# A change to a kernel

A Trainium2 kernel in raw Bass for eight cores. Each change is traced through the code before it is run; then its result is given, and at the end why.

## The inputs

From the reference program:

~~~python
D_MODEL = 1024
BATCH = 1
SEQ = 512
DEPTH = 2
N_A_LAYERS = DEPTH // 2
CONV_WIDTH = 3
PATTERNS = ((128, 1), (512, 4), (2048, 16))
N_GROUPS = len(PATTERNS)
H_G = 8
HEAD_DIM = 64
D_FF = 4 * D_MODEL
EPS = 1e-5
ALIBI_MAX_BIAS = 8.0
NEG_INF = -1e30
kernel_name = 'yoco_shortconv_dilated_attn_trunk'
_drawn_inputs = setup_inputs
def setup_inputs(seed: int = 0) -> dict:
    key = jax.random.key(seed)
    ks = jax.random.split(key, 14)
    n_a = N_A_LAYERS
    n_b = DEPTH - N_A_LAYERS
    qw = N_GROUPS * H_G * HEAD_DIM
    f32 = jnp.float32
    nrm = lambda k, shape: jax.random.normal(k, shape, f32)
    return {
        'x': nrm(ks[0], (BATCH, SEQ, D_MODEL)),
        'norm_mix': 1.0 + 0.05 * nrm(ks[1], (DEPTH, D_MODEL)),
        'norm_mlp': 1.0 + 0.05 * nrm(ks[2], (DEPTH, D_MODEL)),
        'w_a_in': nrm(ks[3], (n_a, D_MODEL, 3 * D_MODEL)) * D_MODEL ** -0.5,
        'conv_w': nrm(ks[4], (n_a, CONV_WIDTH, D_MODEL)) * CONV_WIDTH ** -0.5,
        'w_a_out': nrm(ks[5], (n_a, D_MODEL, D_MODEL)) * D_MODEL ** -0.5,
        'norm_kv': 1.0 + 0.05 * nrm(ks[6], (D_MODEL,)),
        'w_kv': nrm(ks[7], (D_MODEL, 2 * qw)) * D_MODEL ** -0.5,
        'w_q': nrm(ks[8], (n_b, D_MODEL, qw)) * D_MODEL ** -0.5,
        'w_o': nrm(ks[9], (n_b, H_G * HEAD_DIM, D_MODEL)) * (H_G * HEAD_DIM) ** -0.5,
        'w_up': nrm(ks[10], (DEPTH, D_MODEL, D_FF)) * D_MODEL ** -0.5,
        'w_down': nrm(ks[11], (DEPTH, D_FF, D_MODEL)) * (0.5 * D_FF ** -0.5),
        'norm_final': 1.0 + 0.05 * nrm(ks[12], (D_MODEL,)),
    }
def setup_inputs(seed=0):
    import zlib
    import numpy as np
    out = dict(_drawn_inputs(seed))
    spreads = {}
    factors = {'norm_kv': 4.213}
    for name, (base, spread) in spreads.items():
        noise = np.random.default_rng([zlib.crc32(name.encode()), seed]).standard_normal(out[name].shape)
        drawn = base * np.exp(spread * noise) if base else spread * noise
        out[name] = __import__('jax').numpy.asarray(drawn.astype(out[name].dtype))
    for name, factor in factors.items():
        out[name] = (out[name] * factor).astype(out[name].dtype)
    return out
~~~

## The kernel

This version passes the check below. Parts that the changes do not touch are left out, as marked.

~~~python
from contextlib import ExitStack
import concourse.bass as bass
from concourse import mybir
F32 = mybir.dt.float32
F32R = mybir.dt.float32r
ALU = mybir.AluOpType
ACT = mybir.ActivationFunctionType
AX = mybir.AxisListType
P = 128
SEQ = 512
D = 1024
KC = D // P
FF = 4 * D
FC = FF // P
N_GROUPS, H_G, HEAD = 3, 8, 64
WIDTH = H_G * HEAD
PAIRS = H_G // 2
DILATIONS = (1, 4, 16)
CLASSES = 4
EPS = 1e-5
MASKED = 2.0 ** 126
N_CORES = 8
WINDOW, FAR, HALO = 256, 64, 2
MAIN = WINDOW + FAR
COLS = MAIN + 2 * FAR + HALO
STRIP = WINDOW // CLASSES
PITCH = (COLS + 15) // 16 * 16
ZONE = 2 * STRIP
# ... lines 29 to 31 left out
FAR_KEYS = FAR + ZONE
SCORES = 2 * FAR_KEYS + NEAR_KEYS
SCORES0 = (2 * FAR_KEYS, 0, FAR_KEYS)
BLOCKS = SCORES // P
PANEL = KC * P
RAW_RING = 12
LOOK = 4
HI_RING = LOOK + 2
HALF = PANEL // 2
# ... lines 41 to 44 left out
TILE_PANELS = KC // 2
Q_P0 = DOWN0 + FC
N_Q = N_GROUPS * TILE_PANELS
K_P0 = Q_P0 + N_Q
N_K = PAIRS * N_GROUPS
V_P0 = K_P0 + N_K
N_V = N_GROUPS * TILE_PANELS
WO0 = V_P0 + N_V
# ... lines 53 to 55 left out
N_PANELS = DOWN1 + FC
H_PLACES, XQ_PLACES = KC * COLS // PANEL, 2 * KC * ZONE // PANEL
H_PLACES_FROM = Q_P0 + RAW_RING + N_Q // 2 + 2
XQ_PLACES_FROM = K_P0 + RAW_RING + H_PLACES
MORE_PLACES = {H_PLACES_FROM: range(RAW_RING, RAW_RING + H_PLACES),
               XQ_PLACES_FROM: range(RAW_RING + H_PLACES, RAW_RING + H_PLACES + XQ_PLACES)}
PLACES = RAW_RING + H_PLACES + XQ_PLACES
SPLIT_END = 4
OUT_ENDS = (0, D // 4, 5 * D // 8, D)
OUT_PIECES = tuple(slice(begin, end) for begin, end in zip(OUT_ENDS, OUT_ENDS[1:]))
BANKS = 4
U_IN = 0
U_OUT = U_IN + 3 * KC
U_UP0 = U_OUT + KC
U_DOWN0 = U_UP0 + FC
U_Q = U_DOWN0 + KC
U_K = U_Q + N_GROUPS
U_V = U_K + N_K
U_PV = U_V + 2 * N_GROUPS
U_UP1 = U_PV + PAIRS
U_DOWN1 = U_UP1 + UP1_TILES
EARLY = 2
WARM_UP = 12
X_POOL = KC - 3
AHEAD = HI_RING + 1
MIX0, GMLP0, GKV, MIX1, GMLP1 = (n * KC for n in range(5))
TAPS = 5 * KC
SLOPES = TAPS + 3 * KC
EPSC = SLOPES + H_G
N_CONST = EPSC + 1
STAT_WIDTHS = (COLS, MAIN)
STAT_TILES = (0, P, NEAR0, NEAR0 + P, Q0)
SPREAD_TILES = (0, 1, 3)
STAT_COLS = len(STAT_TILES)
Q_STAT = STAT_TILES.index(Q0)
ALL, TOP, BOTTOM = slice(0, P), slice(0, STRIP), slice(STRIP, P)
V_GROUPS = (1, 2, 0)
V_TILES = (((0, ALL, 0), (P, TOP, 1)), ((Q0, BOTTOM, 1), (0, ALL, 2)), ((NEAR0, ALL, 3), (NEAR0 + P, ALL, 4)))
V_STRIPS = ((0, 1), (1, 0))
P_RING = 4
SQUARES_AT, SPREAD_AT = 3, 8
FIRST_SCORES, PAIR_EVERY, TURN_AFTER = N_GROUPS, 5, 3
def scores_at(t):
    pair, rest = divmod(t - FIRST_SCORES, PAIR_EVERY)
    return pair if rest == 0 and 0 <= pair < PAIRS else None
def turn_at(t):
    pair, rest = divmod(t - FIRST_SCORES, PAIR_EVERY)
    return 2 * pair + rest - TURN_AFTER if rest >= TURN_AFTER and 0 <= pair < PAIRS else None
def panel_places():
    free, users, places = list(range(RAW_RING)), {}, []
    for p in range(N_PANELS):
        free = [*MORE_PLACES.get(p, ()), *free]
        place = free.pop(0)
        free.append(place)
        users.setdefault(place, []).append(p)
        places.append((place, users[place][-2] if len(users[place]) > 1 else None, len(users[place])))
    return places
class Steps:
    def __init__(self):
        self.n = 0
    def add(self):
        self.n += 1
        return 1
def yoco_core(nc, x_t, weights, consts, dist, gain_final, ident, out_q):
    ctx = ExitStack()
    with ctx:
        base = (nc.sbuf_base + 63) // 64 * 64
        ctx.enter_context(nc.sbuf_tensor("slab", [P, (nc.sbuf_usable_end - base - 128) // 4], F32))
        end = nc.sbuf_usable_end - 64
        def place(name, shape, dt, offset):
            size = 4
            for n in shape:
                size *= n
            after = offset + (size + 31) // 32 * 32
            assert after <= end, (name, after - end)
            return nc.alloc_sbuf_tensor_at(name, [P, *shape], dtype=dt, offset=offset), after
# ... lines 132 to 180 left out
        idn, at = place("idn", [P], F32, at)
# ... lines 182 to 188 left out
        o_hi, at = place("o_hi", [PAIRS, ZONE], F32R, at)
        o_lo, at = place("o_lo", [PAIRS, ZONE], F32R, at)
# ... lines 191 to 209 left out
        assert at <= dist_area
        h1_t, at = place("h1_t", [D], F32, dist_area)
        assert at <= strip_area
        gfin, at = place("gfin", [D], F32, strip_area)
        assert at <= z_end
        score_banks = ctx.enter_context(nc.psum_tensor("score_banks", [P, 2 * HALF], F32))
        turn_banks = ctx.enter_context(nc.psum_tensor("turn_banks", [P, 2 * HALF], F32))
        banks = [ctx.enter_context(nc.psum_tensor(f"bank{n}", [P, HALF], F32)) for n in range(BANKS)]
        stat = turn_banks[:, HALF:]
        def sem(name):
            return ctx.enter_context(nc.semaphore(name))
# ... lines 221 to 226 left out
        ones_ready = sem("ones_ready")
        hi_done, lo_done, panel_done = sem("hi_done"), sem("lo_done"), sem("panel_done")
        act_freed, dve_freed = sem("act_freed"), sem("dve_freed")
        xhi_done, xn_ready = sem("xhi_done"), sem("xn_ready")
# ... lines 231 to 244 left out
        exp_done, rec_ready = sem("exp_done"), sem("rec_ready")
        pv_done, ohi_done, o_ready = sem("pv_done"), sem("ohi_done"), sem("o_ready")
        wo_half, h1a_ready, h1b_ready, h1_turned = sem("wo_half"), sem("h1a_ready"), sem("h1b_ready"), sem("h1_turned")
        xn1hi_done, xn1hi_act, xn1_ready = sem("xn1hi_done"), sem("xn1hi_act"), sem("xn1_ready")
        ss1_done, ss1_ready, std1_done, inv1_ready = (sem(n) for n in ("ss1_done", "ss1_ready", "std1_done",
                                                                       "inv1_ready"))
# ... lines 251 to 256 left out
        def freed(u):
            by_act = [(U_UP0, U_DOWN0), (U_PV - 2, U_PV), (U_UP1, U_DOWN1)]
            count = sum(max(0, min(u + 1, end) - begin) for begin, end in by_act)
            if any(begin <= u < end for begin, end in by_act):
                return act_freed, count
            return dve_freed, u + 1 - count
        def bank(u):
            return score_banks[:, u * HALF:(u + 1) * HALF] if u < EARLY else banks[u % BANKS]
        places = panel_places()
        raw_by_place = [ap[:, n, :] for ap, count in ((w_raw, RAW_RING), (h_raw, H_PLACES), (xq_raw, XQ_PLACES))
# ... lines 267 to 269 left out
        def panel_raw(p):
            return raw_by_place[places[p][0]]
        def panel_lo(p):
            return lo_by_place[places[p][0]]
        def landed(p):
            place, _, uses = places[p]
            return raw_ready[place], 16 * uses
        def hi_slot(p):
            return p % HI_RING
        def other_half(rows):
            return BOTTOM if rows == TOP else TOP
        def other_tile(first):
            return STAT_TILES.index(P + Q0 - first)
        def first_classes(ap):
            return ap.rearrange("p (i r) -> p r i", r=CLASSES)[:, 0:2, :]
        def other_classes(ap):
            return ap.rearrange("p (i r) -> p i r", r=CLASSES)[:, :, 2:]
        def in_strips(ap):
            return ap.rearrange("p (r i) -> p r i", r=2)
        def in_twos(ap):
            return ap.rearrange("p (i r) -> p i r", r=2)
        block = ctx.enter_context(nc.Block())
        @block.sync
        def _(sp):
            def load(p):
                place, before, _ = places[p]
                if p == H_PLACES_FROM:
                    sp.wait_ge(hq_ready, KC)
                if p == XQ_PLACES_FROM:
                    sp.wait_ge(panel_done, K_P0)
                if before is not None:
                    sp.wait_ge(panel_done, before + 1)
                sp.dma_start(panel_raw(p), weights[p]).then_inc(raw_ready[place], 16)
            def load_x(chunks):
                for k in chunks:
                    sp.dma_start(h[:, k, :], x_t[k]).then_inc(x_ready[k], 16)
            def load_half(p, half, ready):
                cols = slice(half * HALF, (half + 1) * HALF)
                sp.dma_start(panel_raw(p)[:, cols], weights[p][:, cols]).then_inc(ready[p], 16)
            load_half(0, 0, half_ready)
            sp.dma_start(cst[:, :], consts).then_inc(cst_ready, 16)
            load_x(range(2))
            load_half(1, 0, half_ready)
            load_x(range(2, KC // 2))
            for p in range(EARLY):
                load_half(p, 1, raw_ready)
            load_x(range(KC // 2, KC))
            for p in range(EARLY, RAW_RING):
                load(p)
            for p in range(RAW_RING, N_PANELS):
                load(p)
                if p == DOWN0 + RAW_RING:
                    sp.dma_start(idn[:, :], ident).then_inc(idn_ready, 16)
                if p == Q_P0 + RAW_RING:
                    sp.dma_start(far_dist[:, :], dist).then_inc(dist_ready, 16)
            sp.wait_ge(panel_done, UP1 + 1)
            sp.dma_start(gfin[:, :], gain_final).then_inc(gfin_ready, 16)
            for n, cols in enumerate(OUT_PIECES):
                sp.wait_ge(out_ready, n + 1)
                sp.dma_start(out_q[:, cols], final[:, cols]).then_inc(out_done, 16)
            sp.wait_ge(out_done, 16 * len(OUT_PIECES))
        @block.tensor
        def _(pe):
            def weights_still(p, out, hi, lo, chunks, cols, first=True, last=True, hi_ready=None, ready=None, ready0=0,
                              w0=0):
                for n, k in enumerate(chunks):
                    if hi_ready is not None:
                        pe.wait_ge(hi_ready, ready0 + k + 1)
                    w = slice((w0 + n) * P, (w0 + n + 1) * P)
                    begins, ends = first and n == 0, last and n == len(chunks) - 1
                    pe.matmul(out, w_hi[:, hi_slot(p), w], hi[:, k, cols], start=begins, stop=False)
                    pe.matmul(out, panel_lo(p)[:, w], hi[:, k, cols], start=False, stop=False)
                    if ready is not None:
                        pe.wait_ge(ready, ready0 + k + 1)
                    mm = pe.matmul(out, w_hi[:, hi_slot(p), w], lo[:, k, cols], start=False, stop=ends)
                return mm
            def tokens_still(p, out, hi, lo, w, first, last, **more):
                pe.matmul(out, hi, w_hi[:, hi_slot(p), w], start=first, stop=False, **more)
                pe.matmul(out, hi, panel_lo(p)[:, w], start=False, stop=False, **more)
                return pe.matmul(out, lo, w_hi[:, hi_slot(p), w], start=False, stop=last, **more)
            halves = slice(0, HALF), slice(HALF, PANEL)
            def sums_of_squares(n):
                pe.wait_ge(sq_ready, n + 1)
                if n:
                    pe.wait_ge(rstd_taken, n)
                pe.matmul(stat[:, 0:STAT_WIDTHS[n]], ones[:, :], sq_sum[:, 0:STAT_WIDTHS[n]], start=True,
                          stop=True).then_inc(ss_done, 1)
            def sorted_sums_of_squares():
                pe.wait_ge(sq_ready, 3)
                pe.wait_ge(rstd_taken, 2)
                for col, t in enumerate(STAT_TILES):
                    mm = pe.matmul(stat[:, col:col + 1], sq[:, t:t + P], ones[:, 0:1], start=col == 0,
                                   stop=col == STAT_COLS - 1, skip_group_check=True)
                mm.then_inc(ss_done, 1)
            def spread():
                pe.wait_ge(inv_ready, 1)
                for col in SPREAD_TILES:
                    t = STAT_TILES[col]
                    mm = pe.matmul(stat[:, t:t + P], roots[:, col:col + 1].broadcast_to([P, P]), idn[:, :],
                                   start=True, stop=True)
                mm.then_inc(inv_spread, 1)
            pe.wait_ge(ones_ready, 1)
            for n in range(WARM_UP):
                pe.matmul(stat[:, 0:P], ones[:, :], ones[:, :], start=True, stop=True)
            for c in range(0, KC, 2):
                for n in range(EARLY):
                    if c == 0:
                        pe.wait_ge(half_lo, n + 1)
                    if c == KC // 2:
                        pe.wait_ge(lo_done, n + 1)
                    mm = weights_still(IN0 + n, bank(U_IN + n)[:, 0:COLS], xn_hi, xn_lo, range(c, c + 2),
                                       slice(0, COLS), first=c == 0, last=c == KC - 2, hi_ready=xhi_done,
                                       ready=xn_ready, w0=c)
                    if c == KC - 2:
                        mm.then_inc(panel_done, 1)
            for n in range(EARLY, 3 * KC):
                p, u, width = IN0 + n, U_IN + n, MAIN if n % 3 == 2 else COLS
                pe.wait_ge(lo_done, p + 1)
                if u - BANKS >= EARLY:
                    pe.wait_ge(*freed(u - BANKS))
# ... lines 390 to 392 left out
            for j in range(KC):
                p, u = OUT0 + j, U_OUT + j
                pe.wait_ge(lo_done, p + 1)
                pe.wait_ge(*freed(u - BANKS))
                weights_still(p, bank(u)[:, 0:MAIN], z_hi, z_lo, range(KC), slice(0, MAIN),
                              hi_ready=zhi_done if j == 0 else None,
                              ready=z_ready if j == 0 else None).then_inc(panel_done, 1)
            for n in range(FC):
                p, u = UP0 + n, U_UP0 + n
                pe.wait_ge(lo_done, p + 1)
                pe.wait_ge(*freed(u - BANKS))
                weights_still(p, bank(u)[:, 0:MAIN], xn_hi, xn_lo, range(KC), slice(0, MAIN),
                              hi_ready=xhi_done if n == 0 else None, ready=xn_ready if n == 0 else None,
                              ready0=KC).then_inc(panel_done, 1)
                if n == 1:
                    sums_of_squares(1)
            for j in range(KC):
                u = U_DOWN0 + j
                pe.wait_ge(*freed(u - BANKS))
                for q in range(FC // KC):
                    p = DOWN0 + j * (FC // KC) + q
                    pe.wait_ge(lo_done, p + 1)
                    weights_still(p, bank(u)[:, 0:MAIN], z_hi, z_lo, range(q * KC, (q + 1) * KC), slice(0, MAIN),
                                  first=q == 0, last=q == FC // KC - 1, hi_ready=zhi_done if j == 0 else None,
                                  ready=z_ready if j == 0 else None,
                                  ready0=KC).then_inc(panel_done, 1)
            def turn_queries(g):
                pe.wait_ge(q_ready, g + 1)
                if g:
                    pe.wait_ge(qt_ready, g)
                for pair in range(PAIRS):
                    cols = slice(pair * P, (pair + 1) * P)
                    mm = pe.transpose(turn_banks[:, cols], q_tok[:, g % 2, cols], idn[:, :])
                mm.then_inc(q_turned, 1)
            pe.wait_ge(idn_ready, 16)
            for t in range(N_Q):
                p, (g, q) = Q_P0 + t, divmod(t, TILE_PANELS)
                u = U_Q + g
                pe.wait_ge(lo_done, p + 1)
                if q == 0:
                    pe.wait_ge(*freed(u - BANKS))
                for c in range(2):
                    k = 2 * q + c
                    if g == 0:
                        pe.wait_ge(xq_ready, k + 1)
                    mm = tokens_still(p, bank(u)[:, :], xq_hi[:, k, :], xq_lo[:, k, :], halves[c], first=k == 0,
                                      last=k == KC - 1)
                mm.then_inc(panel_done, 1)
                if t == SQUARES_AT:
                    sorted_sums_of_squares()
                if t == SPREAD_AT:
                    spread()
                if g and q == 2:
                    turn_queries(g - 1)
            def scores(pair):
                pe.wait_ge(key_added, (pair + 1) * (N_GROUPS - 1))
                if pair == 0:
                    pe.wait_ge(qt_ready, N_GROUPS)
                    pe.wait_ge(rstd_taken, 3)
                else:
                    pe.wait_ge(s_used, 2 * pair)
                    pe.wait_ge(t_used, 2 * pair)
                near = SCORES0[0]
                for g, first, end in ((1, 0, FAR_KEYS), (2, FAR_KEYS, near), (0, near, HALF), (0, HALF, SCORES)):
                    for e, out in enumerate((score_banks, turn_banks)):
                        heads = slice(e * HEAD, (e + 1) * HEAD)
                        mm = pe.matmul(out[:, first:end], q_t[heads, pair, g, :], k_t[heads, pair, first:end],
                                       start=True, stop=True)
                mm.then_inc(s_done, 1)
            def turn_probs(n):
                pe.wait_ge(p_ready, n + 1)
                pe.wait_ge(s_used, n // 2 * 2 + 2)
                if n:
                    pe.wait_ge(t_used, n)
                for b in range(BLOCKS):
                    mm = pe.transpose(turn_banks[:, b * P:(b + 1) * P], prob[:, n % P_RING, b * P:(b + 1) * P],
                                      idn[:, :])
                mm.then_inc(t_done, 1)
            def attention_steps(t):
                if turn_at(t) is not None:
                    turn_probs(turn_at(t))
                if scores_at(t) is not None:
                    scores(scores_at(t))
            for t in range(N_K):
                p, u, g = K_P0 + t, U_K + t, t % N_GROUPS
                first, keys = (NEAR0, NEAR_KEYS) if g == 0 else (0, FAR_KEYS)
                pe.wait_ge(lo_done, p + 1)
                pe.wait_ge(*freed(u - BANKS))
                if g == 0:
                    weights_still(p, bank(u)[:, 0:keys], xkv_hi, xkv_lo, range(KC), slice(first, first + keys),
                                  hi_ready=xkvhi_done if t == 0 else None,
                                  ready=xkv_ready if t == 0 else None).then_inc(panel_done, 1)
                else:
                    both = bank(u)[:, 0:2 * keys].rearrange("p (a b) -> p a b", a=2)
                    for k in range(KC):
                        w = slice(k * P, (k + 1) * P)
                        pe.matmul(both, w_hi[:, hi_slot(p), w], xkv[:, k, :, 0:keys], start=k == 0, stop=False,
                                  skip_group_check=True)
                        mm = pe.matmul(bank(u)[:, 0:keys], panel_lo(p)[:, w], xkv_hi[:, k, 0:keys], start=False,
                                       stop=k == KC - 1, skip_group_check=True)
                    mm.then_inc(panel_done, 1)
                if t == 1:
                    turn_queries(N_GROUPS - 1)
                attention_steps(t)
            for t in range(N_V):
                p, (g, q) = V_P0 + t, divmod(t, TILE_PANELS)
                pe.wait_ge(lo_done, p + 1)
                for part, (first, _, _) in enumerate(V_TILES[g]):
                    u, tokens = U_V + 2 * g + part, slice(first, first + P)
                    if q == 0:
                        pe.wait_ge(*freed(u - BANKS))
                    if (g, part) in V_STRIPS:
                        if q == 0:
                            pe.wait_ge(strip_ready, 2)
                        for c in range(2):
                            k = 2 * q + c
                            both = third_strip[:, k, :, :].rearrange("p a b -> p (a b)")
                            pe.matmul(bank(u)[:, :], both, w_hi[:, hi_slot(p), halves[c]], start=k == 0, stop=False)
                            mm = pe.matmul(bank(u)[:, :], both, panel_lo(p)[:, halves[c]], start=False,
                                           stop=k == KC - 1)
                        continue
                    for c in range(2):
                        k = 2 * q + c
                        mm = tokens_still(p, bank(u)[:, :], xkv_hi[:, k, tokens], xkv_lo[:, k, tokens], halves[c],
                                          first=k == 0, last=k == KC - 1)
                mm.then_inc(panel_done, 1)
                attention_steps(N_K + t)
            pe.wait_ge(s_used, H_G)
            for j in range(KC):
                if j == 0:
                    pe.wait_ge(hq_ready, KC)
                pe.matmul(score_banks[:, j * P:(j + 1) * P], h_q[:, j, :], idn[:, :],
                          start=j % (KC // 2) == 0, stop=False, skip_group_check=True)
            def attend(pair):
                u = U_PV + pair
                pe.wait_ge(*freed(u - BANKS))
                if pair == 0:
                    pe.wait_ge(*freed(U_PV - 1))
                    pe.wait_ge(*freed(U_PV - 3))
                pe.wait_ge(t_used, 2 * pair + 2)
                for b in range(BLOCKS):
                    for e in range(2):
                        n = 2 * pair + e
                        mm = pe.matmul(bank(u)[e * HEAD:(e + 1) * HEAD, 0:ZONE], v_sb[:, b, n * HEAD:(n + 1) * HEAD],
                                       prob_t[:, n, b * P:(b + 1) * P], start=b == 0, stop=b == BLOCKS - 1)
                mm.then_inc(pv_done, 1)
            def project(pair):
                p, last = WO0 + pair, pair == PAIRS - 1
                pe.wait_ge(o_ready, pair + 1)
                pe.wait_ge(lo_done, p + 1)
                for part in range(2):
                    mm = tokens_still(p, score_banks[:, halves[part]], o_hi[:, pair, :], o_lo[:, pair, :], halves[part],
                                      first=False, last=last, skip_group_check=True)
                    if last and part == 0:
                        mm.then_inc(wo_half, 1)
                mm.then_inc(panel_done, 1)
            attend(0)
            attend(1)
            project(0)
            attend(2)
            project(1)
            attend(3)
            project(2)
            project(3)
            pe.wait_ge(t_used, H_G)
            for j in range(KC):
                if j % (KC // 2) == 0:
                    pe.wait_ge(h1a_ready if j == 0 else h1b_ready, 1)
                mm = pe.transpose(turn_banks[:, j * P:(j + 1) * P], h1_t[:, j * P:(j + 1) * P], idn[:, :])
                if j % (KC // 2) == KC // 2 - 1:
                    mm.then_inc(h1_turned, 1)
            def turn_z(n):
                pe.wait_ge(zz_ready, n + 1)
                if n < 2:
                    pe.wait_ge(xn1_ready, (n + 1) * (KC // 2))
                else:
                    pe.wait_ge(z1_ready, n - 1)
                for i in range(HALF // P):
                    c = n % 2 * HALF + i * P
                    mm = pe.transpose(turn_banks[:, c:c + P], zz[:, n % 2, i * P:(i + 1) * P], idn[:, :])
                mm.then_inc(zt_done, 1)
            for n in range(UP1_TILES):
                u = U_UP1 + n
                pe.wait_ge(*freed(u - BANKS))
                for q in range(TILE_PANELS):
                    p = UP1 + n * TILE_PANELS + q
                    pe.wait_ge(lo_done, p + 1)
                    for c in range(2):
                        k = 2 * q + c
                        if n == 0:
                            pe.wait_ge(xn1_ready, k + 1)
                        mm = tokens_still(p, bank(u)[:, :], xn1_hi[:, k, :], xn1_lo[:, k, :], halves[c], first=k == 0,
                                          last=k == KC - 1)
                    mm.then_inc(panel_done, 1)
                if n:
                    turn_z(n - 1)
            for part in range(2):
                pe.wait_ge(*freed(U_DOWN1 + part - BANKS))
            def down(k, part):
                pe.wait_ge(lo_done, DOWN1 + k + 1)
                pe.wait_ge(z1_ready, k // (HALF // P) + 1)
                return tokens_still(DOWN1 + k, bank(U_DOWN1 + part)[:, :], z1_hi[:, k, :], z1_lo[:, k, :], halves[part],
                                    first=k == 0, last=k == FC - 1)
            for k in range(FC - SPLIT_END):
                down(k, 0)
                down(k, 1).then_inc(panel_done, 1)
                if k == TILE_PANELS - 1:
                    turn_z(UP1_TILES - 1)
            for k in range(FC - SPLIT_END, FC):
                mm = down(k, 0)
            mm.then_inc(down_half, 1)
            for k in range(FC - SPLIT_END, FC):
                down(k, 1).then_inc(panel_done, 1)
        @block.scalar
        def _(act):
            def hi_part(p):
                if p < N_PANELS:
                    act.wait_ge(*landed(p))
                    if p >= HI_RING:
                        act.wait_ge(panel_done, p - HI_RING + 1)
                    act.copy(w_hi[:, hi_slot(p), :], panel_raw(p)).then_inc(hi_done, 1)
            def gained(out, in_, gain, j):
                return act.activation(out, in_, ACT.Copy, scale=cst[:, gain + j:gain + j + 1])
            def root(n, to, width):
                act.wait_ge(ss_done, n + 1)
                act.activation(to[:, 0:width], stat[:, 0:width], ACT.Sqrt, scale=1.0 / D,
                               bias=cst[:, EPSC:EPSC + 1]).then_inc(std_done, 1)
            act.wait_ge(ones_ready, 1)
            act.activation(roots[:, 0:1], ones[:, 0:1], ACT.Sqrt)
            def first_hi(p, half, ready, done):
                cols = slice(half * HALF, (half + 1) * HALF)
                act.wait_ge(ready[p], 16)
                act.copy(w_hi[:, p, cols], panel_raw(p)[:, cols]).then_inc(done, 1)
            def x_hi(chunks):
                for k in chunks:
                    act.wait_ge(x_ready[k], 16)
                    gained(xn_hi[:, k, :], h[:, k, :], MIX0, k).then_inc(xhi_done, 1)
# ... lines 630 to 677 left out
            def copy_probs(n):
                act.wait_ge(t_done, n + 1)
                act.copy(prob_t[:, n, :], turn_banks[:, 0:SCORES]).then_inc(t_used, 1)
            def exponentials(n):
                act.wait_ge(mx_ready, n + 1)
                s = prob[:, n % P_RING, :]
                act.activation(s, s, ACT.Exp, bias=negm[:, n:n + 1],
                               accum_out=ss_head[:, n:n + 1]).then_inc(exp_done, 1)
            def probabilities(n):
                s = prob[:, n % P_RING, :]
                act.wait_ge(exp_done, n + 1)
                act.wait_ge(rec_ready, n + 1)
                act.activation(s, s, ACT.Copy, scale=rec[:, n:n + 1]).then_inc(p_ready, 1)
            def copy_keys(t):
                n = t // N_GROUPS * (N_GROUPS - 1) + t % N_GROUPS - 1
                act.wait_ge(panel_done, K_P0 + t + 1)
                if n >= 2:
                    act.wait_ge(key_added, n - 1)
                act.copy(key_part[:, n % 2, :], bank(U_K + t)[:, FAR_KEYS:2 * FAR_KEYS]).then_inc(key_copied, 1)
            def copy_queries(g):
                act.wait_ge(q_turned, g + 1)
                turned = turn_banks[:, 0:HALF].rearrange("p (a q) -> p a q", q=ZONE)
                act.copy(q_t[:, :, g, :], turned).then_inc(qt_ready, 1)
            for t in range(N_Q):
                hi_part(Q_P0 + t + LOOK)
                g, q = divmod(t, TILE_PANELS)
                if t == SQUARES_AT:
                    root(2, roots, STAT_COLS)
                if g and q == 2:
                    copy_queries(g - 1)
            for t in range(N_K + N_V):
                if turn_at(t) is not None:
                    copy_probs(turn_at(t))
                hi_part(K_P0 + t + LOOK)
                if t < N_K and t % N_GROUPS:
                    copy_keys(t)
                if t == 1:
                    copy_queries(N_GROUPS - 1)
                if scores_at(t - 1) is not None:
                    for e in range(2):
                        probabilities(2 * scores_at(t - 1) + e)
                if t >= N_K and (t - N_K) % TILE_PANELS == TILE_PANELS - 1:
                    g = (t - N_K) // TILE_PANELS
                    act.wait_ge(panel_done, K_P0 + t + 1)
                    for part, (first, rows, b) in enumerate(V_TILES[g]):
                        u, col = U_V + 2 * g + part, STAT_TILES.index(first)
                        if (g, part) in V_STRIPS:
                            other, col = other_half(rows), other_tile(first)
                            act.activation(strip_part[rows, :], bank(u)[other, :], ACT.Copy,
                                           scale=roots[other, col:col + 1]).then_inc(strip_shifted, 1)
# ... lines 728 to 733 left out
            for pair in range(PAIRS):
                act.wait_ge(pv_done, pair + 1)
                act.copy(o_hi[:, pair, :], bank(U_PV + pair)[:, 0:ZONE]).then_inc(ohi_done, 1)
                hi_part(WO0 + pair + LOOK)
            act.wait_ge(wo_half, 1)
            act.copy(h1_t[:, 0:HALF], score_banks[:, 0:HALF]).then_inc(h1a_ready, 1)
            act.wait_ge(panel_done, WO0 + PAIRS)
            act.copy(h1_t[:, HALF:], score_banks[:, HALF:]).then_inc(h1b_ready, 1)
            act.wait_ge(h1_turned, 2)
            for j in range(KC // 2, KC):
                gained(xn1_hi[:, j, :], turn_banks[:, j * P:(j + 1) * P], GMLP1, j).then_inc(xn1hi_act, 1)
            for part, ready in enumerate((h1a_ready, h1b_ready)):
                act.wait_ge(ready, 1)
# ... lines 747 to 749 left out
            def z1_hi_part(n):
                act.wait_ge(zt_done, n + 1)
                c = HALF // P
                act.copy(z1_hi[:, n * c:(n + 1) * c, :].rearrange("p a b -> p (a b)"),
                         turn_banks[:, n % 2 * HALF:(n % 2 + 1) * HALF]).then_inc(z1hi_done, 1)
            for n in range(UP1_TILES):
                u = U_UP1 + n
# ... lines 757 to 784 left out
        def _(dve):
            steps = Steps()
            def step(ins):
                ins.then_inc(dve_step, steps.add())
                dve.wait_ge(dve_step, steps.n)
            def lo_part(p):
                if p < N_PANELS:
                    dve.wait_ge(hi_done, p + 1)
                    dve.tensor_tensor(panel_lo(p), panel_raw(p), w_hi[:, hi_slot(p), :].bitcast(F32),
                                      ALU.subtract).then_inc(lo_done, 1)
            def gained_lo(lo, in_, gain, j, hi):
                return dve.scalar_tensor_tensor(out=lo, in0=in_, scalar=cst[:, gain + j:gain + j + 1],
                                                in1=hi.bitcast(F32), op0=ALU.mult, op1=ALU.subtract)
            def inverse_roots(root, mean, sums, offset=EPS, apart=False):
                dve.tensor_scalar(mean, sums, 1.0 / D, offset, ALU.mult, ALU.add).then_inc(dve_step, steps.add())
                step(dve.reciprocal(root, root))
# ... lines 801 to 810 left out
            def inverse_rms(n):
                cols = slice(0, STAT_WIDTHS[n])
                dve.wait_ge(std_done, n + 1)
                step(inverse_roots(rstd[:, cols], rstd2[:, cols], stat[:, cols]))
                step(dve.tensor_tensor(rstd2[:, cols], rstd[:, cols], rstd[:, cols], ALU.mult))
                dve.sem_inc(rstd_taken, 1)
            def first_lo(p, half, hi_ready, done):
                cols = slice(half * HALF, (half + 1) * HALF)
                dve.wait_ge(hi_ready, p + 1)
                dve.tensor_tensor(panel_lo(p)[:, cols], panel_raw(p)[:, cols], w_hi[:, p, cols].bitcast(F32),
                                  ALU.subtract).then_inc(done, 1)
            def x_lo(chunks):
                for k in chunks:
                    dve.wait_ge(xhi_done, k + 1)
                    gained_lo(xn_lo[:, k, :], h[:, k, :], MIX0, k, xn_hi[:, k, :]).then_inc(xn_ready, 1)
# ... lines 826 to 921 left out
            def softmax_max(n):
                dve.wait_ge(s_done, n // 2 + 1)
                if n >= P_RING:
                    dve.wait_ge(t_done, n - P_RING + 1)
                s, products = prob[:, n % P_RING, :], (score_banks, turn_banks)[n % 2]
                dve.scalar_tensor_tensor(out=s, in0=far_dist[:, :], scalar=cst[:, SLOPES + n:SLOPES + n + 1],
                                         in1=products[:, 0:SCORES], op0=ALU.mult, op1=ALU.add).then_inc(s_used, 1)
                dve.wait_ge(s_used, n + 1)
                step(dve.tensor_reduce(mx[:, n:n + 1], s, AX.X, ALU.max))
                dve.tensor_scalar(negm[:, n:n + 1], mx[:, n:n + 1], -1.0, None, ALU.mult).then_inc(mx_ready, 1)
            def invert_sums(n):
                dve.wait_ge(exp_done, n + 1)
                dve.reciprocal(rec[:, n:n + 1], ss_head[:, n:n + 1]).then_inc(rec_ready, 1)
# ... lines 935 to 956 left out
            for t in range(N_K + N_V):
                if t < N_K:
# ... lines 959 to 961 left out
                    if g == 0:
                        dve.tensor_tensor(to[:, 0:NEAR_KEYS], sums[:, 0:NEAR_KEYS], rstd[:, NEAR0:NEAR0 + NEAR_KEYS],
                                          ALU.mult).then_inc(dve_freed, 1)
                    else:
                        n = pair * (N_GROUPS - 1) + g - 1
                        part = key_part[:, n % 2, :]
                        dve.wait_ge(key_copied, n + 1)
                        dve.tensor_tensor(part, sums[:, 0:FAR_KEYS], part, ALU.add).then_inc(dve_freed, 1)
                        dve.wait_ge(*freed(u))
                        ends = (0, FAR_KEYS) if g == 1 else (0, P, FAR_KEYS)
                        for begin, end in reversed(tuple(zip(ends, ends[1:]))):
                            ins = dve.tensor_tensor(to[:, 0:end - begin], part[:, begin:end], rstd[:, begin:end],
                                                    ALU.mult)
                            to = to[:, end - begin:]
                        ins.then_inc(key_added, 1)
                if scores_at(t) is not None:
                    for e in range(2):
                        softmax_max(2 * scores_at(t) + e)
                lo_part(K_P0 + t + LOOK)
                if t >= N_K and (t - N_K) % TILE_PANELS == TILE_PANELS - 1:
                    g = (t - N_K) // TILE_PANELS
                    for part, (first, rows, b) in enumerate(V_TILES[g]):
                        u, col = U_V + 2 * g + part, STAT_TILES.index(first)
                        if (g, part) in V_STRIPS:
                            dve.wait_ge(strip_shifted, V_STRIPS.index((g, part)) + 1)
                            dve.scalar_tensor_tensor(out=v_sb[rows, b, :], in0=bank(u)[rows, :],
                                                     scalar=roots[rows, col:col + 1], in1=strip_part[rows, :],
                                                     op0=ALU.mult, op1=ALU.add).then_inc(dve_freed, 1)
                        elif g < N_GROUPS - 1:
                            dve.wait_ge(panel_done, K_P0 + t + 1)
                            dve.tensor_scalar(v_sb[rows, b, :], bank(u)[rows, :], roots[rows, col:col + 1], None,
                                              ALU.mult).then_inc(dve_freed, 1)
                if scores_at(t) is not None:
                    for e in range(2):
                        invert_sums(2 * scores_at(t) + e)
            for pair in range(PAIRS):
                dve.wait_ge(ohi_done, pair + 1)
                dve.tensor_tensor(o_lo[:, pair, :], bank(U_PV + pair)[:, 0:ZONE],
                                  o_hi[:, pair, :].bitcast(F32), ALU.subtract).then_inc(o_ready, 1)
                dve.wait_ge(o_ready, pair + 1)
                dve.sem_inc(dve_freed, 1)
                lo_part(WO0 + pair + LOOK)
            for j in range(KC):
                dve.wait_ge(h1_turned, j // (KC // 2) + 1)
                turned = turn_banks[:, j * P:(j + 1) * P]
                if j < KC // 2:
                    dve.tensor_scalar(xn1_hi[:, j, :], turned, cst[:, GMLP1 + j:GMLP1 + j + 1], None,
                                      ALU.mult).then_inc(xn1hi_done, 1)
                    dve.wait_ge(xn1hi_done, j + 1)
                else:
                    dve.wait_ge(xn1hi_act, KC // 2)
                gained_lo(xn1_lo[:, j, :], turned, GMLP1, j, xn1_hi[:, j, :]).then_inc(xn1_ready, 1)
            dve.wait_ge(ss1_done, 2)
            dve.tensor_tensor(ss1[:, 2:3], ss1[:, 0:1], ss1[:, 1:2], ALU.add).then_inc(ss1_ready, 1)
            def z1_lo_part(n):
                c = HALF // P
                dve.wait_ge(z1hi_done, n + 1)
                dve.tensor_tensor(z1_lo[:, n * c:(n + 1) * c, :].rearrange("p a b -> p (a b)"),
                                  turn_banks[:, n % 2 * HALF:(n % 2 + 1) * HALF],
                                  z1_hi[:, n * c:(n + 1) * c, :].rearrange("p a b -> p (a b)").bitcast(F32),
                                  ALU.subtract).then_inc(z1_ready, 1)
            for n in range(UP1_TILES):
                u = U_UP1 + n
                for q in range(TILE_PANELS):
                    if q == TILE_PANELS - 1:
                        dve.wait_ge(*freed(u))
                        if n >= 2:
                            dve.wait_ge(zt_done, n - 1)
                        dve.tensor_tensor(zz[:, n % 2, :], relu1[:, n % 2, :], relu1[:, n % 2, :],
                                          ALU.mult).then_inc(zz_ready, 1)
                    lo_part(UP1 + n * TILE_PANELS + q + LOOK)
                if n == 0:
                    dve.wait_ge(ss1_ready, 1)
                    dve.wait_ge(std1_done, 1)
                    inverse_roots(root1[:, :], ms1[:, :], ss1[:, 2:3]).then_inc(inv1_ready, 1)
                    dve.wait_ge(inv1_ready, 1)
                    step(dve.tensor_tensor(rstd1_sq[:, :], root1[:, :], root1[:, :], ALU.mult))
                else:
                    z1_lo_part(n - 1)
            for k in range(FC):
                lo_part(DOWN1 + k + LOOK)
                if k == TILE_PANELS - 1:
                    z1_lo_part(UP1_TILES - 1)
            for part in range(2):
                cols, u = slice(part * HALF, (part + 1) * HALF), U_DOWN1 + part
                if part == 0:
                    dve.wait_ge(down_half, 1)
                else:
                    dve.wait_ge(panel_done, N_PANELS)
                dve.scalar_tensor_tensor(out=h2[:, cols], in0=bank(u)[:, :], scalar=rstd1_sq[:, 0:1],
                                         in1=h1_t[:, cols], op0=ALU.mult, op1=ALU.add).then_inc(h2_ready, 1)
                if part == 0:
                    dve.wait_ge(h2_squared, 1)
# ... lines 1055 to 1059 left out
            inverse_roots(root1[:, :], ms1[:, :], ss_final[:, 1:2], ms_first[:, 0:1],
                          apart=True).then_inc(invf_ready, 1)
            dve.wait_ge(invf_ready, 1)
            for cols in OUT_PIECES:
                dve.wait_ge(h2g_ready, 1 if cols.stop <= HALF else 2)
                dve.tensor_scalar(final[:, cols], h2_gained[:, cols], root1[:, 0:1], ms1[:, 0:1], ALU.mult,
                                  ALU.mult).then_inc(out_ready, 1)
        @block.gpsimd
        def _(pool):
            pool.memset(ones[:, :], 1.0).then_inc(ones_ready, 1)
            steps = Steps()
            def squares(width, chunks, ready):
                for k in range(chunks):
                    pool.wait_ge(*ready(k))
                    if steps.n:
                        pool.wait_ge(sq_step, steps.n)
                    to = sq if k else sq_sum
                    ins = pool.tensor_tensor(to[:, 0:width], h[:, k, 0:width], h[:, k, 0:width], ALU.mult)
                    if k:
# ... lines 1079 to 1107 left out
def build(nc, arrays):
    ins = {n: nc.dram_tensor(n, a.shape, F32, kind="ExternalInput").ap() for n, a in arrays.items()}
    out_q = nc.dram_tensor("out_q", (ZONE, D), F32, kind="ExternalOutput").ap()
    yoco_core(nc, ins["x_t"], ins["weights"], ins["consts"], ins["dist"], ins["gain_final"], ins["ident"], out_q)
def core_tokens(core):
    by_class = [CLASSES * i for i in range(FAR)]
    if core < 4:
        start = WINDOW + core
        return start, [core + i for i in by_class], (3 * P, SEQ), (core,)
    a = core % 2 * 2
    if core < 6:
        half = by_class[:FAR // 2]
        return P + a, [a + i for i in half] + [a + 1 + i for i in half], (2 * P, 3 * P), (a, a + 1)
    return a, [-1] * (FAR - a) + list(range(a)), (0, WINDOW), (a, a + 1)
def kernel(x, norm_mix, norm_mlp, w_a_in, conv_w, w_a_out, norm_kv, w_kv, w_q, w_o, w_up, w_down, norm_final):
# ... lines 1123 to 1129 left out
    def blocks(w, row, col, rows=D, width=P):
        return w[row:row + rows, col:col + width].reshape(rows // P, P, width).transpose(1, 0, 2)
# ... lines 1132 to 1138 left out
    for g in range(N_GROUPS):
        panels += [blocks(w_q[0], 2 * q * P, g * WIDTH, 2 * P, HALF) for q in range(TILE_PANELS)]
    for pair in range(PAIRS):
        for g in range(N_GROUPS):
            panels.append(blocks(w_kv, 0, g * 2 * WIDTH + pair * P))
    for g in V_GROUPS:
        panels += [blocks(w_kv, 2 * q * P, (2 * g + 1) * WIDTH, 2 * P, HALF) for q in range(TILE_PANELS)]
    panels += [w_o[0][pair * P:(pair + 1) * P] for pair in range(PAIRS)]
    for n in range(UP1_TILES):
        panels += [blocks(w_up[1], 2 * q * P, n * HALF, 2 * P, HALF) for q in range(TILE_PANELS)]
# ... lines 1149 to 1158 left out
    for core in range(N_CORES):
# ... lines 1160 to 1185 left out
    for core in range(N_CORES):
# ... lines 1187 to 1193 left out
~~~

## The check

Each version is built for the chip and then run in the instruction-level simulator with its race detector on. The run must end, and the outputs must be finite and agree with the reference within bounds. A version can fail by a data race, a semaphore race, a deadlock, NaN or inf, wrong values, a read of memory that it has not written, or a refusal by the build. The simulator fills memory that was never written with NaN and refuses most reads of bytes that still belong to an earlier tile.

## Change 1, to the kernel above

~~~diff
--- before.py
+++ after.py
@@ -343,9 +343,11 @@
                         pe.wait_ge(ready, ready0 + k + 1)
                     mm = pe.matmul(out, w_hi[:, hi_slot(p), w], lo[:, k, cols], start=False, stop=ends)
                 return mm
-            def tokens_still(p, out, hi, lo, w, first, last, **more):
+            def tokens_still(p, out, hi, lo, w, first, last, lo_ready=None, **more):
                 pe.matmul(out, hi, w_hi[:, hi_slot(p), w], start=first, stop=False, **more)
                 pe.matmul(out, hi, panel_lo(p)[:, w], start=False, stop=False, **more)
+                if lo_ready is not None:
+                    pe.wait_ge(*lo_ready)
                 return pe.matmul(out, lo, w_hi[:, hi_slot(p), w], start=False, stop=last, **more)
             halves = slice(0, HALF), slice(HALF, PANEL)
             def sums_of_squares(n):
@@ -536,31 +538,32 @@
                         mm = pe.matmul(bank(u)[e * HEAD:(e + 1) * HEAD, 0:ZONE], v_sb[:, b, n * HEAD:(n + 1) * HEAD],
                                        prob_t[:, n, b * P:(b + 1) * P], start=b == 0, stop=b == BLOCKS - 1)
                 mm.then_inc(pv_done, 1)
-            def project(pair):
-                p, last = WO0 + pair, pair == PAIRS - 1
-                pe.wait_ge(o_ready, pair + 1)
-                pe.wait_ge(lo_done, p + 1)
-                for part in range(2):
-                    mm = tokens_still(p, score_banks[:, halves[part]], o_hi[:, pair, :], o_lo[:, pair, :], halves[part],
-                                      first=False, last=last, skip_group_check=True)
-                    if last and part == 0:
-                        mm.then_inc(wo_half, 1)
-                mm.then_inc(panel_done, 1)
+            def project(pair, part):
+                p = WO0 + pair
+                if part == 0:
+                    pe.wait_ge(o_ready, pair + 1)
+                    pe.wait_ge(lo_done, p + 1)
+                return tokens_still(p, score_banks[:, halves[part]], o_hi[:, pair, :], o_lo[:, pair, :], halves[part],
+                                    first=False, last=pair == PAIRS - 1, skip_group_check=True)
+            def turn_h1(part):
+                pe.wait_ge((h1a_ready, h1b_ready)[part], 1)
+                for j in range(part * (KC // 2), (part + 1) * (KC // 2)):
+                    mm = pe.transpose(turn_banks[:, j * P:(j + 1) * P], h1_t[:, j * P:(j + 1) * P], idn[:, :])
+                mm.then_inc(h1_turned, 1)
             attend(0)
             attend(1)
-            project(0)
+            project(0, 0)
+            project(0, 1).then_inc(panel_done, 1)
             attend(2)
-            project(1)
+            project(1, 0)
+            project(1, 1).then_inc(panel_done, 1)
             attend(3)
-            project(2)
-            project(3)
+            project(2, 0)
+            project(3, 0).then_inc(wo_half, 1)
+            project(2, 1).then_inc(panel_done, 1)
             pe.wait_ge(t_used, H_G)
-            for j in range(KC):
-                if j % (KC // 2) == 0:
-                    pe.wait_ge(h1a_ready if j == 0 else h1b_ready, 1)
-                mm = pe.transpose(turn_banks[:, j * P:(j + 1) * P], h1_t[:, j * P:(j + 1) * P], idn[:, :])
-                if j % (KC // 2) == KC // 2 - 1:
-                    mm.then_inc(h1_turned, 1)
+            turn_h1(0)
+            project(3, 1).then_inc(panel_done, 1)
             def turn_z(n):
                 pe.wait_ge(zz_ready, n + 1)
                 if n < 2:
@@ -579,11 +582,15 @@
                     pe.wait_ge(lo_done, p + 1)
                     for c in range(2):
                         k = 2 * q + c
-                        if n == 0:
-                            pe.wait_ge(xn1_ready, k + 1)
+                        if n == 0 and k < KC // 2:
+                            pe.wait_ge(xn1hi_done, k + 1)
+                        elif n == 0:
+                            pe.wait_ge(xn1hi_act, k - KC // 2 + 1)
                         mm = tokens_still(p, bank(u)[:, :], xn1_hi[:, k, :], xn1_lo[:, k, :], halves[c], first=k == 0,
-                                          last=k == KC - 1)
+                                          last=k == KC - 1, lo_ready=(xn1_ready, k + 1) if n == 0 else None)
                     mm.then_inc(panel_done, 1)
+                    if n == 0 and q == 0:
+                        turn_h1(1)
                 if n:
                     turn_z(n - 1)
             for part in range(2):
@@ -1009,7 +1016,7 @@
                                       ALU.mult).then_inc(xn1hi_done, 1)
                     dve.wait_ge(xn1hi_done, j + 1)
                 else:
-                    dve.wait_ge(xn1hi_act, KC // 2)
+                    dve.wait_ge(xn1hi_act, j - KC // 2 + 1)
                 gained_lo(xn1_lo[:, j, :], turned, GMLP1, j, xn1_hi[:, j, :]).then_inc(xn1_ready, 1)
             dve.wait_ge(ss1_done, 2)
             dve.tensor_tensor(ss1[:, 2:3], ss1[:, 0:1], ss1[:, 1:2], ALU.add).then_inc(ss1_ready, 1)
~~~

### Trace

1. Hunks in order.
- `tokens_still` gains `lo_ready`, a wait before its third matmul.
- `project(pair)` becomes `project(pair, part)`, and its increments move to the calls. `turn_h1(part)` is new, four transposes into one bank of `turn_banks`. The tail order is now 2.0, 3.0 (`wo_half`), 2.1, `turn_h1(0)`, 3.1.
- The first `UP1` tile waits on `xn1hi_done` or `xn1hi_act` for hi and on `xn1_ready` for lo. `turn_h1(1)` follows q == 0.
- On Vector, `xn1hi_act >= KC // 2` becomes `j - KC // 2 + 1`.

2. `lo_ready` first. At n=0, k=0 PE waits `xn1hi_done >= 1`, reads `xn1_hi[:, 0, :]` twice, then waits `xn1_ready >= 1` and reads lo. At k=3 the values are 4 and 4. At k=4 they are `xn1hi_act >= 1` and `xn1_ready >= 5`, and at k=7 they are 4 and 8. Each semaphore has one engine incrementing it in order. For n>0 the argument is None, after PE has already waited for 8. All reads here follow their writes.

3. Do the sums in `score_banks` stay whole? It is 1024 fp32 per partition, two banks, and part 0 and part 1 are one bank each. The identity matmuls start each bank once, and all projections use `first=False`. Part 0 receives pairs 0, 1, 2, 3, and part 1 the same. The Trainium skill's PSUM page states that matmuls start and complete in program order, so `wo_half` on 3.0 covers all of bank 0. ACT then copies `score_banks[:, 0:HALF]` while PE writes 2.1 into the other bank. That pair does not collide.

4. Does `panel_done` keep its meaning? The increments are 0.1, 1.1, 2.1, 3.1, in panel order. Slot reuse: `hi_part(WO0 + 8)` waits `panel_done >= WO0 + 3`, which needs 2.1, the last reader of panel WO0+2. The raw load into an old place waits `before + 1`, which has the same meaning. `project(3, 0)` waits `o_ready >= 4` and `lo_done >= WO0 + 4`. Vector's step t=23 of the K/V loop gives `lo_part(WO0 + 3)`, so that count arrives. Part 1 of each pair has no waits, but part 0 of the same pair came earlier on PE.

5. Could the reordered tail deadlock? PE at `turn_h1(0)` waits `h1a_ready`. ACT reaches that copy after four `o_hi` copies and `hi_part(WO0 + 7)`, which needs `panel_done >= WO0 + 2`, met by 1.1, and then `wo_half`. No link needs 3.1. ACT next waits `panel_done >= WO0 + PAIRS`, given by 3.1, copies the second half, increments `h1b_ready` and waits `h1_turned >= 2`.

6. PE meanwhile enters n=0, q=0. It needs `lo_done >= UP1 + 1`. Taking UP1 as WO0+4 (its line is left out), that part was made by `lo_part(WO0 + 0 + LOOK)` in the projection loop. It also needs `xn1_ready` 1 and 2, which Vector gives after `h1_turned >= 1`. Then `turn_h1(1)` waits `h1b_ready`, already due, and raises `h1_turned` to 2, which releases ACT. Vector at j=4 waits `h1_turned >= 2` and `xn1hi_act >= 1`. The chain has no cycle.

7. Banks around the transposes. `turn_h1(1)` writes columns 512..1023 of `turn_banks`, bank 1 of the pair, while Vector may read columns 0..511 in bank 0. `t_used >= H_G` was waited before either, so the probability copies are out. `turn_z(0)` waits `xn1_ready >= 4` and `turn_z(1)` waits for 8, and lo part 7 implies ACT's hi part 7. The open accumulation group in `bank(U_UP1)` lies in another bank. PE against the readers is ordered.

8. Early writing of `xn1_hi` now overlaps `project(3, 1)`, which still reads `o_hi` and `o_lo`. The placement of `xn1_hi` is left out, so whether they share bytes cannot be settled here.

9. Now the last hunk. ACT, after `h1_turned >= 2`, runs for j = 4, 5, 6, 7: `gained(xn1_hi[:, j, :], turn_banks[:, j * P:(j + 1) * P], GMLP1, j).then_inc(xn1hi_act, 1)`. Vector runs `gained_lo(xn1_lo[:, j, :], turned, ...)` with `turned = turn_banks[:, j * P:(j + 1) * P]`. Before, Vector waited `xn1hi_act >= 4`, so all four ACT reads were over. Now at j=4 it waits for 1. At that moment ACT goes on to j=5, with no wait between its iterations.

10. Bytes: j=4 covers columns 512..639 and j=5 covers 640..767. Both lie in the 2 KiB bank of columns 512..1023, over all 128 partitions. The value dependency is satisfied, since `xn1_hi[:, 4, :]` is complete. Is the bank shared at one time? Vector j=4 against ACT j=5 has no ordering edge, and neither have j=5 against 6 and j=6 against 7. The Trainium skill's PSUM page says two engines on one bank and quadrant collide even for two reads at disjoint columns, with an error and wrong data.

11. Is Vector perhaps always late? Its j=0..3 work needs only `h1_turned >= 1`, long before `turn_h1(1)`. PE itself waits for Vector's j=0 and j=1 before that turn. Vector is therefore likely parked at j=4 and starts as ACT starts j=5. Elsewhere the two engines keep apart on one bank: `key_copied` before the sum, `strip_shifted` before the strip, `ohi_done` before `o_lo`, and `z1hi_done` before `z1_lo`. The removed full count was the same kind of guard.

12. Weighing: the reordered projections, semaphore counts and split turns hold. The relaxed `xn1hi_act` wait leaves ACT and Vector reading one bank of `turn_banks` unordered, three times per run. Possible aliasing of `xn1_hi` is unresolved and would be a race too. The forecast is a PSUM bank conflict reported as a data race. The remaining doubt is whether the check counts two reads as a conflict.

Verdict before the run: it fails with a data race (chance of passing: 22 in 100).

### Result

The version failed with a data race.

~~~text
PsumBankConflict: PSUM bank conflict (core 0): DVE READ(turn_banks) and the earlier Activation READ(turn_banks) both use PSUM bank 3, partitions 0-31, and nothing orders them: the earlier instruction is Activation instruction #318 and engine DVE is only synchronized with Activation instructions through #315.
Prior Instruction I-5290 : ACT Activation out=[dt.float32r@xn1_hi_102_set+896:[[1024, 128], [1, 128]]] in=[dt.float32@turn_banks_set+896:[[1024, 128], [1, 128]], 0, dt.float32@cst_65_set+39:[[73, 128], [1, 1]], 0] func=ActivationFunctionType.Copy  update:S[xn1hi_act]++1
Current Instruction I-6567 : DVE TensorScalarPtr wait:S[xn1hi_act]>=1 out=[dt.float32r@xn1_lo_103_set+512:[[1024, 128], [1, 128]]] in=[dt.float32@turn_banks_set+512:[[1024, 128], [1, 128]], dt.float32@cst_65_set+36:[[73, 128], [1, 1]], dt.float32@xn1_hi_102_set+512:[[1024, 128], [1, 128]]] op0=AluOpType.mult reverse0=False op1=AluOpType.subtract reverse1=False apply_transpose=False is_tensor_scalar_addr=False is_scalar_tensor_tensor=True is_tensor_tensor_scan=False negate_second_output=False  update:S[xn1_ready]++1
~~~

## Trying a fix

Steps 9 and 10 found it. Vector's read at offset 512 (j=4) waits only for `xn1hi_act` 1, Activation #315; #318, offset 896 (j=7), reads the same bank 3 unordered. The repair restores the full count on Vector alone, because TensorE reads only `xn1_hi` in SBUF.

~~~diff
--- before.py
+++ after.py
@@ -1017,5 +1017,5 @@
                     dve.wait_ge(xn1hi_done, j + 1)
                 else:
-                    dve.wait_ge(xn1hi_act, j - KC // 2 + 1)
+                    dve.wait_ge(xn1hi_act, KC // 2)
                 gained_lo(xn1_lo[:, j, :], turned, GMLP1, j, xn1_hi[:, j, :]).then_inc(xn1_ready, 1)
             dve.wait_ge(ss1_done, 2)
~~~

At count 4 all four Activation reads of bank 3 precede Vector's first. Activation's four steps wait only for `h1_turned >= 2`, so no cycle forms, and TensorE's finer hi waits stay. The remaining risk is a fault behind this one, such as `xn1_hi` sharing bytes with operands of `project(3, 1)`. The detector had already reached Vector's j=4 without naming one, so that weighs little. Chance of passing: 91 in 100.

The patched version passed the check.

The pass confirms that the full count orders Vector's reads of bank 3 after Activation's, though the patched version was not run on a chip. The patch cures the fault and takes back only the last hunk, giving up the overlap of Vector's j = 4 to 6 with Activation's later copies. "TensorE reads only `xn1_hi` in SBUF" is too narrow: those matmuls also read `w_hi`, `panel_lo` and `xn1_lo`. No printed line shows another place to mend.

## Why change 1 failed

The Trainium skill's PSUM page gives the rule: two different engines on one bank and quadrant collide, reads against reads included, even at disjoint columns. Before the change `dve.wait_ge(xn1hi_act, KC // 2)` protected these lines. On a chip the page gives status 1004 and mostly wrong data in colliding readers when the accesses overlap in time; no such run was made here, but harm is likely.

The trace in hindsight. The forecast was right, and steps 9 and 10 decided it. Step 12's "three times per run" undercounts: the unordered pairs are six, Vector j=4 against ACT 5, 6 and 7, j=5 against 6 and 7, j=6 against 7. Step 10 lists only the three neighbouring ones, while the message names 4 against 7. The doubt of step 12, whether two reads count, is settled: they do. Step 6 took `UP1` from a left-out line. Step 8 left the placement of `xn1_hi` open; the patched version keeps that overlap with `project(3, 1)` and the check raised nothing there. The reordered projections and split turns also stand in the patched version.

To carry over. When a wait for a whole batch is relaxed to one item at a time, check whether the producer's later items read or write the same PSUM bank, in the same 32-partition quadrant, as the consumer. A satisfied value dependency on one item does not order the two engines' other accesses to that bank and quadrant, and two reads collide too.
